# A change to a kernel

A Trainium2 kernel in raw Bass. Each change is traced through the code before it is run; then its result is given, and at the end why.

## The inputs

From the reference program:

~~~python
D_MODEL = 1024
BATCH = 1
SEQ = 256
DEPTH = 1
CTX_LEN = 256
GRID_W = 64
EPS = 1e-6
N_MOD = 6
GDN_HEADS = 8
GDN_HEAD_DIM = 128
GDN_WIDTH = GDN_HEADS * GDN_HEAD_DIM
GDN_CHUNK = 64
CONV_SIZE = 3
GLA_HEADS = 4
GLA_KEY_DIM = D_MODEL // 2
GLA_VALUE_DIM = D_MODEL
GLA_DK = GLA_KEY_DIM // GLA_HEADS
GLA_DV = GLA_VALUE_DIM // GLA_HEADS
GLA_GATE_RANK = 16
GLA_GATE_NORMALIZER = 16.0
GLA_CHUNK = 64
N_EXPERTS = 32
TOP_K = 4
D_EXPERT = D_MODEL
SWIGLU_LIMIT = 7.0
SWIGLU_ALPHA = 1.702
MOE_BLOCK = 128
IN_SPLITS = (GDN_WIDTH, GDN_WIDTH, GDN_WIDTH, GDN_WIDTH, 2 * GDN_HEADS, 2 * GDN_HEADS,
             GLA_KEY_DIM, GLA_KEY_DIM, GLA_VALUE_DIM, GLA_VALUE_DIM, 2 * GLA_GATE_RANK, 2 * D_MODEL)
D_IN = 4 * GDN_WIDTH + 4 * GDN_HEADS + 2 * GLA_KEY_DIM + 2 * GLA_VALUE_DIM + 2 * GLA_GATE_RANK + 2 * D_MODEL
F32 = jnp.float32
_first_inputs = first_inputs
_narrow_inputs = first_inputs
DEPTH_2 = 2
N_META = 16
A_HEAD_DIM = 64
A_W = D_MODEL // 2
IDX_HEADS = 8
def setup_inputs(seed=0):
    out = dict(first_inputs(seed))
    for name, value in second_inputs(seed + 1).items():
        if name != "x":
            out[name + "_2"] = value
    return out
def setup_inputs(seed=0):
    import zlib
    import numpy as np
    out = dict(_drawn_inputs(seed))
    spreads = {}
    factors = {'diff_lambda_2': 4.054}
    for name, (base, spread) in spreads.items():
        noise = np.random.default_rng([zlib.crc32(name.encode()), seed]).standard_normal(out[name].shape)
        drawn = base * np.exp(spread * noise) if base else spread * noise
        out[name] = jnp.asarray(drawn.astype(out[name].dtype))
    for name, factor in factors.items():
        out[name] = (out[name] * factor).astype(out[name].dtype)
    return out
~~~

## The kernel

This version passes the check below. Parts that the changes do not touch are left out, as marked.

~~~python
import contextlib
import math
import concourse.bass as bass
import numpy as np
from concourse import mybir
from concourse.alu_op_type import AluOpType as ALU
F32 = mybir.dt.float32
FR = mybir.dt.float32r
U32 = mybir.dt.uint32
ACT = mybir.ActivationFunctionType
AX = mybir.AxisListType
P = 128
D = 1024
KT = D // P
CTX, LAT = 256, 256
TOK = CTX + LAT
EPS = 1e-6
C = 64
NT = TOK // P
GDN_H, GLA_H = 8, 4
# ... lines 21 to 27 left out
COL_GQ, COL_GK, COL_GV, COL_RB, COL_LR, COL_GATE = 4128, 4640, 5152, 6176, 7200, 7232
# ... lines 29 to 32 left out
META = 16
# ... lines 34 to 37 left out
SLOTS = 64
# ... lines 39 to 45 left out
K_FOLD = K_SLOT + P
Q = P // 4
K_QUAD = K_FOLD + SLOTS
K_N = K_QUAD + Q
HP = P // 2
# ... lines 51 to 84 left out
        for lv in range(LEVELS - 1):
# ... lines 86 to 93 left out
    cs = np.stack([np.tile(np.cos(ang), (4, 1)), np.tile(np.sin(ang), (4, 1))], 1).astype(np.float32)
# ... lines 95 to 115 left out
    def wait(self, n=None):
# ... lines 117 to 123 left out
def stage(nc, names, held=()):
    with contextlib.ExitStack() as ctx:
        sems = [ctx.enter_context(nc.semaphore(n)) for n in names.split()]
        with nc.Block(no_gpsimd_drain=True) as block:
            yield (block, *sems)
        with nc.Block(no_gpsimd_drain=True) as block:
            every = [*sems, *held]
            @block.vector
            def _(dve):
                for s in every[0::4]:
                    dve.sem_clear(s)
            @block.scalar
            def _(act):
                for s in every[1::4]:
                    act.sem_clear(s)
            @block.tensor
            def _(pe):
                for s in every[2::4]:
                    pe.sem_clear(s)
            @block.sync
            def _(sp):
                for s in every[3::4]:
                    sp.sem_clear(s)
# ... lines 147 to 149 left out
        def _(dve):
            for s in sems[0::4]:
                dve.sem_clear(s)
        @block.scalar
        def _(act):
            for s in sems[1::4]:
                act.sem_clear(s)
        @block.tensor
        def _(pe):
            for s in sems[2::4]:
                pe.sem_clear(s)
        @block.sync
        def _(sp):
            for s in sems[3::4]:
                sp.sem_clear(s)
def rsqrt_stage(nc, tag, ps, src, tiles, n, width, ones, sq, rinv, mean_of, eps=EPS):
    with stage(nc, f"{tag}_sq {tag}_sum {tag}_var {tag}_std {tag}_inv") as (block, squared, summed, var, std, inv):
        @block.vector
        def _(dve):
            for k in range(tiles):
                dve.tensor_tensor(sq[:, k, :n], src(k), src(k), ALU.mult).then_inc(squared, 1)
            dve.wait_ge(summed, 1)
            dve.tensor_scalar(rinv, ps[:, :n], 1.0 / mean_of, eps, ALU.mult, ALU.add).then_inc(var, 1)
            dve.wait_ge(std, 1)
            dve.reciprocal(rinv, rinv).then_inc(inv, 1)
        @block.tensor
        def _(pe):
            for k in range(tiles):
                pe.wait_ge(squared, k + 1)
                ins = pe.matmul(ps[:, :n], ones, sq[:, k, :n], start=(k == 0), stop=(k == tiles - 1))
            ins.then_inc(summed, 1)
        @block.scalar
        def _(act):
            act.wait_ge(var, 1)
            act.activation(rinv, rinv, ACT.Sqrt).then_inc(std, 1)
def both_types(ctx, nc, name, shape):
    with nc.sbuf_tensor(name, shape, F32) as plain:
        pass
    return plain, ctx.enter_context(nc.sbuf_tensor(f"{name}_r", shape, FR))
class Split:
    def __init__(self, raw, lo, hi, xs):
        self.raw, self.lo, self.hi, self.xs = raw, lo, hi, xs
    @classmethod
    def alloc(cls, ctx, nc, name, n):
        raw, lo = both_types(ctx, nc, f"{name}_raw", [P, KT, 8 * P])
        hi = ctx.enter_context(nc.sbuf_tensor(f"{name}_hi", [P, RING_HI, 8 * P], FR))
        xs = ctx.enter_context(nc.sbuf_tensor(f"{name}_xs", [P, RING_HI, 2, n], FR))
        return cls(raw, lo, [hi[:, i, :] for i in range(RING_HI)], xs)
def split_project(nc, tag, ps, buf, wview, blocks, tiles, rhs, n, evac):
    cols = tiles * P
    raw, lo, hi, xs = buf.raw, buf.lo, buf.hi, buf.xs
# ... lines 201 to 203 left out
        def _(sp):
            with sp.Fori(0, blocks) as b:
                for k in range(KT):
                    sp.wait_ge(used, b * KT + (k + 1))
                    sp.dma_start(raw[:, k, :cols], wview(b, k)).then_inc(loaded[k], 16)
        @block.scalar
        def _(act):
            with act.Fori(0, blocks) as b:
                for k in range(KT):
                    act.wait_ge(loaded[k], b * 16 + 16)
                    act.wait_ge(used, b * KT + (k + 1 + KT - RING_HI))
                    act.activation(xs[:, k % RING_HI, 0, :n], rhs(b, k), ACT.Copy).then_inc(his, 1)
                    act.activation(hi[k % RING_HI][:, :cols], raw[:, k, :cols], ACT.Copy).then_inc(his, 1)
        @block.tensor
        def _(pe):
            pe.sem_inc(used, KT)
            with pe.Fori(0, blocks) as b:
                for k in range(KT):
                    pe.wait_ge(los, b * 2 * KT + 2 * (k + 1))
                    x_hi, x_lo = xs[:, k % RING_HI, 0, :n], xs[:, k % RING_HI, 1, :n]
                    for m in range(tiles):
                        w_hi = hi[k % RING_HI][:, m * P:(m + 1) * P]
                        w_lo = lo[:, k, m * P:(m + 1) * P]
                        if k == 0:
                            pe.wait_ge(taken, b * tiles + (m + 1))
                        pe.matmul(ps[m][:, :n], w_hi, x_hi, start=(k == 0), stop=False)
                        pe.matmul(ps[m][:, :n], w_hi, x_lo, start=False, stop=False)
                        ins = pe.matmul(ps[m][:, :n], w_lo, x_hi, start=False, stop=(k == KT - 1))
                        if k == KT - 1:
                            ins.then_inc(done, 1)
                    if k < KT - 1:
                        ins.then_inc(used, 1)
                pe.wait_ge(done, b * tiles + tiles)
                pe.sem_inc(used, 1)
# ... lines 238 to 262 left out
RING_HI = 4
# ... lines 264 to 266 left out
def build(nc, a, out):
    with contextlib.ExitStack() as ctx:
        def sb(name, shape, c=ctx, dt=F32):
            return c.enter_context(nc.sbuf_tensor(name, shape, dt))
        ps = Banks(ctx.enter_context(nc.psum_tensor("banks", [P, 8, 512], F32)))
        con = sb("con", [P, K_N])
        vec = sb("vec", [P, 8 * P])
        xT = sb("xT", [P, KT, LAT])
        modT = sb("modT", [P, 48, 2])
        metaT = sb("metaT", [P, KT, META])
# ... lines 277 to 297 stand in the diff
class First:
    def __init__(self, ctx, nc, hT_lo):
        def sb(name, shape, dt=F32):
            return ctx.enter_context(nc.sbuf_tensor(name, shape, dt))
        self.gcon = sb("gcon", [P, G_N])
        self.rowc = sb("rowc", [P, 2, 2 * GDN_H])
        with nc.sbuf_tensor("hot2", [32, 2 * T2], F32) as self.hot, nc.sbuf_tensor("rel2", [32, 12], F32) as self.rel:
            pass
        self.XT = sb("XT", [P, 2, 3 * P])
        with nc.sbuf_tensor("meta_tok", [META, D], F32) as self.meta:
            pass
        self.X = sb("X", [P, 2, NT, P])
# ... lines 310 to 315 stand in the diff
        self.hot_in = ctx.enter_context(nc.semaphore("ba_hot"))
        self.loaded = [ctx.enter_context(nc.semaphore(f"gdn_w{n}")) for n in range(4)]
    def load(self, sp, a, h, n):
# ... lines 319 to 325 stand in the diff
        stg = sb("stg", [P, 8, P])
        tokens = first.tokens
        allT = sb("allT", [P, KT, TOK])
# ... lines 329 to 334 stand in the diff
            (0, V_C, a["c"].rearrange("a (k p) -> (a k) p", p=P)),
# ... lines 336 to 354 left out
        mod_in = [ctx.enter_context(nc.semaphore(f"mod_in{k}")) for k in range(KT)]
        def quarter(g):
            return slice(g * Q, (g + 1) * Q)
        bmod = vec[:, V_BMOD:V_BMOD + 48]
        with stage(nc, "pre_rows pre_late pre_tok pre_con pre_t pre_late_t pre_k pre_e pre_late_e pre_tok_e mod_cs mod_latent mod_mm mod_row "
# ... lines 360 to 363 left out
            def _(sp):
                sp.dma_start(con[:, :], a["k_con"]).then_inc(con_in, 16)
                sp.dma_start(tokens[:, 0:2, :], a["ctx"].rearrange("a (t p) d -> p (a t) d", p=P)).then_inc(tok_in, 16)
                sp.dma_start(tokens[:, 2:4, :], a["x"].rearrange("a (t p) d -> p (a t) d", p=P)).then_inc(tok_in, 16)
                for k in range(KT):
                    sp.dma_start(ring[:, k, :], a["w_mod"][0][k * P:(k + 1) * P, 0:4 * 512]).then_inc(mod_in[k], 16)
                sp.dma_start(wba[:, :, :], a["w_in"][0, :, COL_BETA:COL_BETA + 32].rearrange("(k p) n -> p k n", p=P)).then_inc(wba_in, 16)
                for n in range(4):
                    first.load(sp, a, 0, n)
                for d, (al, dt) in enumerate((("a_log_f", "dt_bias_f"), ("a_log_b", "dt_bias_b"))):
                    for n, x in enumerate((al, dt)):
                        sp.dma_start(first.rowc[:, n, d * GDN_H:(d + 1) * GDN_H], a[x].broadcast_to([P, GDN_H])).then_inc(first.w_ready, 16)
                sp.dma_start(first.gcon[:, :], a["k_gdn"]).then_inc(first.w_ready, 16)
                sp.dma_start(first.hot[:, :], a["k_hot"]).then_inc(first.hot_in, 16)
                sp.dma_start(first.rel[:, :], a["rel_bias_2"]).then_inc(first.hot_in, 16)
                sp.dma_start(first.meta[:, :], a["meta_2"]).then_inc(first.hot_in, 16)
            @block.gpsimd
            def _(pool):
                pool.memset(pairs[:, :, :], 0.0).then_inc(latent, 1)
                pool.wait_ge(tok_v, KT)
                pool.tensor_copy(xT[:, :, :], allT[:, :, CTX:TOK]).then_inc(latent, 1)
            @block.scalar
            def _(act):
                for g, r, src in rows:
                    act.dma_start(stg[r:r + src.shape[0], g, :], src).then_inc(rows_in if g < 2 else late_in, 16)
                    if g == 1 and r == 16:
                        for half in range(2):
                            act.dma_start(stg[20:22, 1, half * 64:half * 64 + 64], a["diff_norm_2"]).then_inc(rows_in, 16)
                act.wait_ge(rows_v, 2)
                act.activation(cs[:, :, :], vec[:, V_C:V_C + 16].rearrange("p (s k) -> p k s", s=2), ACT.Silu)
                act.wait_ge(latent, 1)
                act.activation(pairs[:, :, 0:2], vec[:, V_C:V_C + 16].rearrange("p (s k) -> p k s", s=2), ACT.Silu).then_inc(cs_in, 1)
                act.preload_act_table(ACT.Sqrt)
                for k in range(KT):
                    act.wait_ge(tok_v, k + 1)
                    act.activation(sq[:, k, :], allT[:, k, :], ACT.Square).then_inc(squared, 1)
                act.wait_ge(var, 1)
                act.activation(rinv[:, :], rinv[:, :], ACT.Sqrt).then_inc(std, 1)
                act.wait_ge(gained, 2)
                act.wait_ge(scaled, KT)
                for k in range(KT):
                    act.activation(hT[:, k, CTX:TOK], allT[:, k, CTX:TOK], ACT.Identity, scale=gain[:, k, 0:1], bias=modT[:, k, 0:1])
# ... lines 406 to 443 left out
            def _(dve):
# ... lines 445 to 471 left out
                dve.tensor_scalar(gain[:, :, :], modT[:, KT:2 * KT, :], 1.0, None, ALU.add).then_inc(gained, 1)
                dve.wait_ge(gained, 1)
                dve.tensor_tensor(gain[:, :, :], gain[:, :, :],
                                  vec[:, V_MIX:V_MIX + KT].unsqueeze(2).broadcast_to([P, KT, 2]), ALU.mult).then_inc(gained, 1)
                dve.wait_ge(gained, 2)
# ... lines 477 to 483 stand in the diff
        def sb(name, shape):
            return ctx.enter_context(nc.sbuf_tensor(name, shape, F32))
        def sems(names):
            return [ctx.enter_context(nc.semaphore(f"gdn_{n}")) for n in names.split()]
        H2 = 2 * H
        brow = sb("brow2", [12, 2 * T2])
# ... lines 490 to 506 left out
        kT = sb("kT", [P, TOK])
        qT = sb("qT", [P, LAT])
        qg = sb("qg", [P, 2, LAT])
        att = sb("att", [P, 2, 2, P])
# ... lines 511 to 518 left out
        S = sb("S", [P, 2, 3, P])
# ... lines 520 to 523 left out
        gcon, hot, rel, meta, rowc, loaded, XT, X = first.gcon, first.hot, first.rel, first.meta, first.rowc, first.loaded, first.XT, first.X
        w_raw, w_lo, w_hi, hT_hi, hT_lo = first.w_raw, first.w_lo, first.w_hi, first.hT_hi, first.hT_lo
        w_ready, hot_in = first.w_ready, first.hot_in
# ... lines 527 to 530 left out
        def over(kind, d, h, ts=slice(0, NT)):
# ... lines 532 to 552 left out
        (k_mm, v_mm, q_mm, z_mm, k_tr, q_tr, v_tr, kT_mm, qT_mm, gram_mm, qk_mm, m_tr, x_mm, up_mm, w_mm, u_mm,
         ws_mm, su_mm, o_mm, f_tr) = sems(
            "k_mm v_mm q_mm z_mm k_tr q_tr v_tr kT_mm qT_mm gram_mm qk_mm m_tr x_mm up_mm w_mm u_mm ws_mm su_mm o_mm f_tr")
        (k_in, v_in, q_in, z_in, silu_k, silu_v, silu_q, silu_z, dec_ex, attd_ex, eg_ex, x_sb, w_sb, squared, std,
         v_sb, kT_sb, qT_sb, o_sb) = sems(
            "k_in v_in q_in z_in silu_k silu_v silu_q silu_z dec_ex attd_ex eg_ex x_sb w_sb squared std v_sb kT_sb qT_sb o_sb")
        (conv, m_v, tt_v, var_v, rin_v, k_v, q_v, on_v, vn_v, s_v, att_v, qg_v, y_v) = sems(
# ... lines 560 to 565 stand in the diff
        part = kT
        def quarter(g):
            return slice(g * Q, (g + 1) * Q)
        NL = LEVELS - 1
        K_AT = ((0, 1), (2, 3), (4,), (5,), (6,), (7,))
        def w_round(act, h, n):
            u = 4 * h + n
            act.wait_ge(loaded[n], 16 * (h + 1))
            if u >= W_HI:
                act.wait_ge((k_mm, v_mm, q_mm, z_mm)[(u - W_HI) % 4], (u - W_HI) // 4 + 1)
# ... lines 576 to 580 left out
        def project(pe, h, n, out, lo, ks):
            u = 4 * h + n
            for k in ks:
# ... lines 584 to 587 left out
                hi = w_hi[:, u % W_HI, k, :]
# ... lines 589 to 650 left out
        def qz_out(act, h):
            act.wait_ge(q_mm, h + 1)
            act.wait_ge(z_mm, h + 1)
            act.activation(padl[:, 2, 1:ROWS + 1, 1:GRID + 1], ps[6][:, 0:LAT].rearrange("p (r c) -> p r c", r=ROWS),
                           ACT.Copy).then_inc(q_in, 1)
            if h >= 3:
                act.wait_ge(y_v, h - 2)
            act.activation(za[:, h % 3, :], ps[6][:, LAT:TOK], ACT.Copy).then_inc(z_in, 1)
        (ba_sum, ba_sb, mm, on_act, on_dve, zeroed, rows, row_act, bias_mm, brow_v) = sems(
            "ba_sum ba_sb ba_mm ba_act ba_v ba_zero ba_row ba_ra ba_bias ba_brow")
        def row_of(pe, h, d, bank):
            for t in range(NT):
                ins = pe.matmul(bank[:, t * P:(t + 1) * P], la[:, t, d * H + h:d * H + h + 1].broadcast_to([P, P]),
                                gcon[:, G_INC + d * P:G_INC + (d + 1) * P], start=True, stop=True)
            ins.then_inc(rows, 1)
        def row_out(act, h, d, bank):
            act.wait_ge(rows, 2 * h + d + 1)
# ... lines 668 to 673 stand in the diff
            def gates_pe(pe):
                pe.wait_ge(wba_in, 16)
                for k in range(KT):
                    ins = pe.matmul(ps[3][quarter(k % 4), :], wba[:, k, :], hT[:, k, :], start=(k < 4), stop=(k >= 4))
                ins.then_inc(ba_sum, 1)
                pe.wait_ge(ba_sb, 1)
                for t in range(NT):
                    ins = pe.matmul(ps[0][:, t * Q:(t + 1) * Q], part[:, t * P:(t + 1) * P], con[:, K_QUAD:K_QUAD + Q], start=True, stop=True)
                ins.then_inc(mm, 1)
                project(pe, 0, 0, ps[6][:, :], 0, range(KT)).then_inc(k_mm, 1)
                pe.wait_ge(on_dve, 8)
                pe.wait_ge(w_ready, 80)
# ... lines 686 to 745 left out
            def gates_dve(dve):
# ... lines 747 to 794 left out
                for i in range(2):
                    dve.wait_ge(bias_mm, i + 1)
                    dve.tensor_copy(brow[:, i * T2:(i + 1) * T2], ps[i][0:12, 0:T2]).then_inc(brow_v, 1)
                dve.wait_ge(bias_mm, 3)
                dve.tensor_copy(metaT[:, :, :], ps[2][:, 0:KT * META].rearrange("p (k t) -> p k t", k=KT)).then_inc(brow_v, 1)
            @block.sync
            def _(sp):
                gates_sp(sp)
                for h in range(2, H):
                    for n, used in enumerate((k_mm, v_mm, q_mm, z_mm)):
                        sp.wait_ge(used, h)
                        first.load(sp, a, h, n)
                    i = 2 * (h - 2)
# ... lines 808 to 813 stand in the diff
                    for d in range(2):
# ... lines 815 to 828 left out
                for s in range(-1, H + 1):
                    if s == 0:
                        pe.wait_ge(brow_v, 3)
                    if live(s):
# ... lines 833 to 841 left out
                        for lv in range(1, LEVELS):
# ... lines 843 to 874 left out
                            for d in range(2):
                                pe.wait_ge(x_sb, 2 * NL * s + 2 * (lv - 1) + d + 1)
                                if last:
                                    for t in range(NT):
                                        at0 = (t // 2 + 1) * P + d * HP
# ... lines 880 to 882 left out
                                else:
                                    for t, g, b in TILES:
                                        at0 = t * (P + HP) + HP + g * HP
# ... lines 886 to 892 left out
                    if live(s):
                        for d in range(2):
# ... lines 895 to 901 left out
                            for t in range(NT):
# ... lines 903 to 908 stand in the diff
                            if n == 2 and live(s) and live(s + 2):
                                pe.wait_ge(row_act, 2 * (s + 2) + 2)
                            for t in range(lo, NT):
                                ins = pe.transpose(ps[b][:, (t - lo) * P:(t - lo + 1) * P], acc[:, n, t * P:(t + 1) * P], ident)
# ... lines 913 to 915 left out
                    for i in range(KT):
# ... lines 917 to 920 left out
                        if live(s):
                            if i in (0, 2, 4):
# ... lines 923 to 928 stand in the diff
                            ins = pe.transpose(ps[4][:, t * P:(t + 1) * P], ktok[:, t, :], ident)
                        ins.then_inc(kT_mm, 1)
                        pe.wait_ge(q_v, s + 2)
                        for t in range(2):
                            ins = pe.transpose(ps[7][:, t * P:(t + 1) * P], qtok[:, t, :], ident)
# ... lines 934 to 1057 left out
            def _(dve):
# ... lines 1059 to 1062 left out
                for s in range(-1, H + 1):
                    if live(s):
                        for lv in range(LEVELS):
# ... lines 1066 to 1078 left out
                            if lv == 0:
# ... lines 1080 to 1088 left out
                                for d in range(2):
                                    dve.tensor_tensor(qg[:, d, :], qT[:, :], eg[:, d, :], ALU.mult).then_inc(qg_v, 1)
                            if live(s + 1):
                                taps(dve, c, s + 1, shares[lv], shares[lv + 1])
                            if lv == NL and live(s + 2):
                                w_rest(dve, s + 2, 1)
# ... lines 1095 to 1101 stand in the diff
                    def new_rows(i):
                        if live(s):
# ... lines 1104 to 1123 left out
                    if live(s + 1) or live(s - 1):
# ... lines 1125 to 1128 left out
                            dve.tensor_scalar(nstd[:, 4:6], nsum[:, 4:6], float(P), P * EPS, ALU.mult, ALU.add)
                            ins = dve.tensor_scalar(nstd[:, 0:4], nsum[:, 0:4], EPS, None, ALU.add)
# ... lines 1131 to 1136 stand in the diff
                    if live(s + 2) and live(s):
                        w_rest(dve, s + 2, 2)
# ... lines 1139 to 1160 left out
                    if live(s - 1):
                        dve.wait_ge(f_tr, s)
# ... lines 1163 to 1168 stand in the diff
            def _(pool):
                gates_pool(pool)
                for s in range(-1, H - 1):
                    h = s + 1
                    pool.wait_ge(row_act, 2 * h + 2)
# ... lines 1174 to 1196 left out
                    if s < 0:
                        pool.wait_ge(on_act, 7)
                        pool.wait_ge(on_dve, 12)
# ... lines 1200 to 1207 left out
                        pool.tensor_tensor(kd[:, d, :, :], ktok[:, :, :], over(EREST, d, h), ALU.mult).then_inc(kd_p, 1)
        clear_all(nc, (k_mm, v_mm, q_mm, z_mm, k_tr, q_tr, v_tr, kT_mm, qT_mm, gram_mm, qk_mm, m_tr, x_mm, up_mm, w_mm, u_mm,
# ... lines 1210 to 1218 stand in the diff
    DV = 2 * P
# ... lines 1220 to 1243 stand in the diff
        otok = sb("lotok", [P, 2, DV])
# ... lines 1245 to 1251 stand in the diff
        def load_mod(sp, u):
            g, half = 4 + u // 2, u % 2
            sp.dma_start(mod_ring[:, u % 3], a["w_mod"][0][half * 4 * P:(half + 1) * 4 * P, g * 512:(g + 1) * 512]
# ... lines 1255 to 1300 stand in the diff
                def late(*units):
                    for u in units:
                        sp.wait_ge(mod_v, KT // 2 * (u - 2))
                        load_mod(sp, u)
                for u in range(3):
                    load_mod(sp, u)
                load_head(sp, 1)
                late(3, 4, 5)
                for h in range(GLA_H - 2):
                    sp.wait_ge(rb_mm, 2 * h + 2)
                    load_head(sp, h + 2)
                    late(*range(6 + 4 * h, 10 + 4 * h))
                late(14, 15)
# ... lines 1314 to 1325 stand in the diff
                        pe.wait_ge(z_v, 2 * h + 1)
                        for k in range(KT):
                            ins = pe.matmul(ps[6][:, 0:LAT], w[:, k, 0:P], hT[:, k, CTX:], start=(k == 0), stop=(k == KT - 1))
                        ins.then_inc(q_mm, 1)
                    elif part == 2:
                        pe.wait_ge(z_v, 2 * h + 2)
                        for k in range(KT):
                            ins = pe.matmul(ps[7][:, :], w[:, k, P:2 * P], hT[:, k, :], start=(k == 0), stop=(k == KT - 1))
# ... lines 1334 to 1430 left out
            def _(dve):
# ... lines 1432 to 1546 left out
                def norm(h, part):
# ... lines 1548 to 1553 left out
                    elif part == 1:
                        dve.wait_ge(sq_a, h + 1)
                        dve.tensor_scalar(oinv[:, :], osum[:, :], 1.0 / DV, EPS, ALU.mult, ALU.add).then_inc(var_v, 1)
                    elif part == 2:
                        dve.wait_ge(std_a, h + 1)
                        dve.reciprocal(oinv[:, :], oinv[:, :]).then_inc(inv_v, 1)
                        dve.wait_ge(inv_v, h + 1)
                        dve.tensor_tensor(otok[:, :, :], otok[:, :, :], oinv[:, :].unsqueeze(2).broadcast_to([P, 2, DV]),
                                          ALU.mult).then_inc(n_v, 1)
                    else:
                        dve.wait_ge(turn_mm, h + 1)
                        dve.wait_ge(silu_a, 2 * h + 2)
                        for e in range(2):
# ... lines 1567 to 1572 stand in the diff
                    for i in range(8):
                        if i < 7:
# ... lines 1575 to 1581 left out
                        elif i == 1:
                            dve.wait_ge(mod_mm, 1)
                            for n in range(2):
                                dve.tensor_copy(mod_ring[:, 0, n, :], ps[6 + n][:, :]).then_inc(mod_sb, 1)
                        elif i == 4:
                            dve.wait_ge(mod_mm, 2)
# ... lines 1588 to 1593 left out
            def _(act):
# ... lines 1595 to 1601 left out
                for h in range(GLA_H):
# ... lines 1603 to 1614 left out
                    for e in range(2):
                        act.wait_ge(rb_mm, 2 * h + e + 1)
                        if h >= 2:
                            act.wait_ge(y_v, h - 1)
                        act.activation(rb[:, h % 2, e, :], ps[6 + e][:, 0:LAT], ACT.Silu).then_inc(silu_a, 1)
                for h in range(GLA_H - 2, GLA_H):
                    root(h)
class Units:
    def __init__(self, ctx, nc, a):
        self.order = stream_order()
        self.w_gu, self.w_down = a["w_gu"][0], a["w_down"][0]
        self.raw = [ctx.enter_context(nc.sbuf_tensor(f"moe_raw{u}", [P, 16 * P], F32, side="right")) for u in range(EARLY_UNITS)]
        self.wr = ctx.enter_context(nc.sbuf_tensor("wr", [P, KT, E_N], F32, side="right"))
        self.br = ctx.enter_context(nc.sbuf_tensor("br", [P, E_N], F32, side="right"))
        self.wr_in = ctx.enter_context(nc.semaphore("r_w"))
        self.loaded = [ctx.enter_context(nc.semaphore(f"unit_in{u}")) for u in range(UNITS)]
    def load(self, sp, n):
        ph, e, q = self.order[n]
        w = self.w_down[e, q * 2 * P:(q + 1) * 2 * P, :] if ph == "d" else \
# ... lines 1634 to 1640 stand in the diff
    at_u = {key: n for n, key in enumerate(U)}
    done_b = {key: n for n, key in enumerate(BLOCKS)}
    phases = ("gate", "outa", "outb", "outm")
    xk = {(ph, k): p * KT + k for p, ph in enumerate(phases) for k in range(KT)}
    with contextlib.ExitStack() as ctx:
# ... lines 1646 to 1652 stand in the diff
        yb = sb("y_b", [P, KT, LAT])
        loads = " ".join(f"mg_in{u}" for u in range(RING))
        with stage(nc, "mg_his mg_los mg_used mg_xhi mg_xlo mg_done mg_taken mg_gated mg_yb " + loads) as \
                (block, his, los, used, x_hi, x_lo, done, taken, gated, yb_v, *loaded):
            def x_of(ph, k):
                return {"gate": hT[:, k, CTX:], "outa": yaT[:, k, :], "outb": ybT[:, k, :], "outm": y[:, k, :]}[ph]
# ... lines 1659 to 1663 left out
            def _(sp):
                for n, (ph, h, k) in enumerate(U):
                    if n >= RING:
                        sp.wait_ge(used, n - RING + 1)
                    w = {"gate": a["w_in"][0][:, COL_GATE:], "outa": a["w_out_a"][0], "outb": a["w_out_b"][0], "outm": a["w_out"][0]}[ph]
                    sp.dma_start(raw[n % RING][:, :], w[k * P:(k + 1) * P, h * W:(h + 1) * W]).then_inc(loaded[n % RING], 16)
                sp.dma_start(units.wr[:, :, :], a["w_router"][0].rearrange("(k p) n -> p k n", p=P)).then_inc(units.wr_in, 16)
                sp.dma_start(units.br[:, :], a["b_router"].broadcast_to([P, E_N])).then_inc(units.wr_in, 16)
                for n in range(EARLY_UNITS):
                    units.load(sp, n)
# ... lines 1674 to 1789 left out
        self.eng, self.sem, self.item, self.per, self.n = eng, sem, item, per, 0
# ... lines 1791 to 1796 left out
UNITS, OVER_UNITS, LATE_UNITS, EARLY_UNITS = 18, 12, 3, 6
# ... lines 1798 to 1808 left out
def experts(nc, a, ps, con, vec, xT, modT, ident, ones, units):
    RMAX = LAT // SLOTS
    NJ = RMAX * E_N
    order, raw, loaded = units.order, units.raw, units.loaded
    place = {unit: n for n, unit in enumerate(order)}
    w_gu, w_down = a["w_gu"][0], a["w_down"][0]
    with contextlib.ExitStack() as ctx:
        def sb(name, shape, dt=F32):
            return ctx.enter_context(nc.sbuf_tensor(name, shape, dt))
# ... lines 1818 to 1823 left out
        with contextlib.ExitStack() as early:
            def tmp(name, shape, dt=F32):
                return early.enter_context(nc.sbuf_tensor(name, shape, dt))
# ... lines 1827 to 1896 left out
        with stage(nc, names, held=[*loaded, wr_in]) as (block, hot, gath, x_out, used, gu_out, turned, t_free, glu, clip,
                                               sig, act_ready, slots, s_out, y_out, bd_in,
                                               r_squared, norm_sum, r_var, r_std, h_ready, logits, h_tok, exps, ranks, h_act,
                                               gate_t, on_dve, scat, o_hot, o_gath, o_x_out,
                                               o_used, o_gu_out, o_turned, o_t_free, o_glu, o_sig, o_act_ready,
                                               o_gcol, o_gt_mm, o_gt_out, o_y_out, o_sc_mm, o_added, o_act_v, o_squared, o_summed, o_var, o_settled, out_act,
# ... lines 1903 to 2244 left out
            def _(sp):
                sp.dma_start(bd, a["b_down"][0]).then_inc(bd_in, 16)
                for n in range(EARLY_UNITS, UNITS - LATE_UNITS):
                    units.load(sp, n)
                sp.wait_ge(on_dve, marks["end"])
                for n in range(UNITS - LATE_UNITS, UNITS):
                    units.load(sp, n)
                for n in range(UNITS, len(order)):
                    sp.wait_ge(used, n - UNITS + 1)
                    units.load(sp, n)
                some = flag_of(sp)
                sp.wait_ge(res, KT)
                further_sp(sp, some)
# ... lines 2258 to 2394 left out
QA, KA, VA, QI, QB, KB, VB, QC, KC, VC, GC = 0, 4, 8, 12, 16, 18, 20, 22, 24, 26, 28
# ... lines 2396 to 2415 left out
    first = l < DEPTH2 - 1
# ... lines 2417 to 2420 left out
    t, br, _, ms = group
# ... lines 2422 to 2461 left out
    exp_n, run = {}, 0
# ... lines 2463 to 2471 left out
    part = table([(l, i, h) for l in range(DEPTH2) for i, g in enumerate(GR[l]) for h in range(len(passes(g)))])
# ... lines 2473 to 2499 left out
        def sb(name, shape, dt=F32, c=ctx):
            return c.enter_context(nc.sbuf_tensor(name, shape, dt))
        hT = sb("h2", [P, KT, T2])
        big = sb("big2", [P, 4 * KT, T2])
        cat = sb("cat", [P, KT, T2])
        cs = sb("cs2", [P, 2, T2])
# ... lines 2506 to 2511 left out
        hi = [sb(f"w2_hi{u}", [P, UNIT2], FR) for u in range(HI2)]
# ... lines 2513 to 2516 left out
        at0 = sb("ret_at0", [META, 4, T2])
# ... lines 2518 to 2543 left out
        spare = [flat[:, VA * T2 + i * 512:VA * T2 + (i + 1) * 512] for i in range(4)] + \
            [flat[:, VB * T2:VB * T2 + 512], flat[:, VC * T2:VC * T2 + 512]]
        sq, fin = big[:, 0:KT, 0:LAT], big[:, KT:2 * KT, 0:LAT]
# ... lines 2547 to 3509 left out
~~~

## The check

Each version is built for the chip and then run in the instruction-level simulator with its race detector on. The run must end, and the outputs must be finite and agree with the reference within bounds. A version can fail by a data race, a semaphore race, a deadlock, NaN or inf, wrong values, a read of memory that it has not written, or a refusal by the build. The simulator fills memory that was never written with NaN and refuses most reads of bytes that still belong to an earlier tile. The race detector takes semaphore waits and drains, with what follows from them, as order. Queue order serves between TensorE's matmuls and transposes, except in the row-tile case below; on another engine it does not order a compute instruction's write after an earlier compute instruction's read, whatever the distance. It also counts as data races, when nothing orders them, two engines on one PSUM bank and 32-partition quadrant, reads included; two matmuls from different row tiles of one tiling mode into one bank and quadrant; and two Pool instructions in which different Q7 cores both read or both write the same 16 partitions, the cores being counted from each operand's start partition. A wait on an engine's compute instruction covers its earlier compute instructions. Most reads of SBUF or PSUM bytes last written under another tensor's name are refused, padding included.

## Change 1, to the kernel above

~~~diff
--- before.py
+++ after.py
@@ -277,21 +277,26 @@
         cs = sb("cs", [P, KT, 2])
         rows_stored = ctx.enter_context(nc.semaphore("bias_rows_stored"))
         wba_in = ctx.enter_context(nc.semaphore("wba_in"))
+        lr_in = ctx.enter_context(nc.semaphore("lr_in"))
+        head0_in = ctx.enter_context(nc.semaphore("gla_w0"))
         ident, ones = con[:, K_ID:K_ID + P], con[:, K_ONE:K_ONE + P]
         ring = ctx.enter_context(contextlib.ExitStack())
         with contextlib.ExitStack() as mix:
             hT, hT_lo = both_types(mix, nc, "hT", [P, KT, TOK])
             wba = sb("wba", [P, KT, 32], mix)
-            pairs = sb("mod_cs32", [P, KT, Q], mix)
+            wg = sb("wg", [3 * 16, GLA_H * P], mix)
+            with nc.sbuf_tensor("lrT", [3 * 16, TOK], F32) as lrT:
+                pass
+            spare = sb("mg_spare", [P, TOK], mix, FR)
             yaT = sb("yaT", [P, GDN_H, LAT], mix)
             with contextlib.ExitStack() as early:
                 first = First(early, nc, hT_lo)
-                prepare(nc, a, ps, con, vec, xT, modT, cs, pairs, hT, wba, wba_in, first, ident, ones)
-                gdn(nc, a, ps, con, vec, hT, yaT, metaT, wba, wba_in, first, rows_stored, ident, ones)
+                prepare(nc, a, ps, con, vec, xT, modT, cs, hT, wba, wba_in, first, ident, ones)
+                gdn(nc, a, ps, con, vec, hT, yaT, metaT, wba, wba_in, wg, lrT, lr_in, head0_in, first, rows_stored, ident, ones)
             ybT = sb("ybT", [P, KT, LAT], mix)
-            gla(nc, a, ps, con, vec, hT, ybT, modT, cs, ident, ones)
+            gla(nc, a, ps, con, vec, hT, ybT, modT, cs, wg, lrT, lr_in, first.head0, head0_in, ident, ones)
             units = Units(ring, nc, a)
-            merge(nc, a, ps, hT, yaT, ybT, xT, modT, units)
+            merge(nc, a, ps, hT, yaT, ybT, xT, modT, spare, units)
         experts(nc, a, ps, con, vec, xT, modT, ident, ones, units)
         ring.close()
         second(nc, a, ps, con, vec, xT, metaT, rows_stored, ident, ones, out)
@@ -310,6 +315,8 @@
         with nc.sbuf_tensor("tokens", [P, NT, D], F32) as self.tokens:
             pass
         self.hT_hi, self.hT_lo = sb("hT_hi", [P, KT, TOK], FR), hT_lo
+        with nc.sbuf_tensor("lw0", [P, KT, 6 * P], F32) as self.head0:
+            pass
         self.w_raw, self.w_lo = both_types(ctx, nc, "gdn_w", [P, 4, KT, P])
         self.w_hi = sb("gdn_w_hi", [P, W_HI, KT, P], FR)
         self.w_ready = ctx.enter_context(nc.semaphore("ba_w"))
@@ -319,7 +326,7 @@
         col = (COL_K, COL_V, COL_Q, COL_ZA)[n] + h * P
         sp.dma_start(self.w_raw[:, n, :, :], a["w_in"][0, :, col:col + P].rearrange("(k p) n -> p k n", p=P)).then_inc(self.loaded[n], 16)
 W_HI = 3
-def prepare(nc, a, ps, con, vec, xT, modT, cs, pairs, hT, wba, wba_in, first, ident, ones):
+def prepare(nc, a, ps, con, vec, xT, modT, cs, hT, wba, wba_in, first, ident, ones):
     with contextlib.ExitStack() as ctx:
         def sb(name, shape):
             return ctx.enter_context(nc.sbuf_tensor(name, shape, F32))
@@ -329,6 +336,7 @@
         sq = hT
         rinv = sb("rinv", [P, TOK])
         gain = sb("gain", [P, KT, 2])
+        pairs = sb("mod_cs32", [P, KT, Q])
         ring = sb("ring_mod", [P, KT, 4 * 512])
         sums = sb("mod_sums", [P, 512])
         rows = [
@@ -477,7 +485,7 @@
                 dve.wait_ge(scaled, KT)
                 for k in range(KT):
                     dve.tensor_scalar(hT[:, k, 0:CTX], allT[:, k, 0:CTX], gain[:, k, 1:2], modT[:, k, 1:2], ALU.mult, ALU.add)
-def gdn(nc, a, ps, con, vec, hT, yaT, metaT, wba, wba_in, first, rows_stored, ident, ones):
+def gdn(nc, a, ps, con, vec, hT, yaT, metaT, wba, wba_in, wg, lrT, lr_in, head0_in, first, rows_stored, ident, ones):
     w_in = a["w_in"]
     H = GDN_H
     with contextlib.ExitStack() as ctx:
@@ -560,6 +568,7 @@
             "conv m_v tt_v var_v rin_v k_v q_v on_v vn_v s_v att_v qg_v y_v")
         (dec_p, attd_p, inc_p, eye_p, vb_p, kbg_p, kd_p, diag_a) = sems("dec_p attd_p inc_p eye_p vb_p kbg_p kd_p diag_a")
         w_hi_a, w_lo_v, h_hi_a, h_lo_v = sems("w_hi_a w_lo_v h_hi_a h_lo_v")
+        h_back, lr_sum, lr_sb, lr_mm = sems("h_back lr_sum lr_sb lr_mm")
         c = Count(None, conv)
         def live(h):
             return 0 <= h < H
@@ -668,6 +677,10 @@
             act.activation(grow[:, d * H + h, :], bank[:, :], ACT.Copy).then_inc(row_act, 1)
         with nc.Block(no_gpsimd_drain=True) as block:
             def gates_sp(sp):
+                sp.wait_ge(ba_sum, 1)
+                sp.dma_start(wba[:, :, :], w_in[0, :, COL_LR:COL_LR + 32].rearrange("(k p) n -> p k n", p=P)).then_inc(lr_in, 16)
+                sp.dma_start(wg[0:16, :], a["gla_gate_w_f"][0]).then_inc(lr_in, 16)
+                sp.dma_start(wg[32:48, :], a["gla_gate_w_b"][0]).then_inc(lr_in, 16)
                 for n, used in enumerate((k_mm, v_mm, q_mm, z_mm)):
                     sp.wait_ge(used, 1)
                     first.load(sp, a, 1, n)
@@ -808,6 +821,9 @@
                     sp.wait_ge(brow_v, 2)
                     sp.dma_start(a["bias_rows"][:, i:i + 2, :].rearrange("p h s -> h p s"),
                                  brow[i:i + 2, :].unsqueeze(1).broadcast_to([2, P, 2 * T2])).then_inc(rows_stored, 16)
+                sp.wait_ge(z_mm, H)
+                load_head0(sp, w_in, first.head0, head0_in)
+                sp.wait_ge(rows_stored, 16 * (H - 2))
             @block.tensor
             def _(pe):
                 def step_ws(s, i):
@@ -903,6 +919,12 @@
                                 ins = pe.matmul(ps[2 + d][:, t * P:(t + 1) * P], Tt[:, d, t, :], vb[:, d, t, :],
                                                 start=(t == 0), stop=True, skip_group_check=True)
                             ins.then_inc(u_mm, 1)
+                    if s == H - 1:
+                        pe.wait_ge(lr_in, 48)
+                        pe.wait_ge(h_back, KT)
+                        for k in range(KT):
+                            ins = pe.matmul(ps[4][quarter(k % 4), :], wba[:, k, :], hT[:, k, :], start=(k < 4), stop=(k >= 4))
+                        ins.then_inc(lr_sum, 1)
                     if live(s + 1):
                         for n, b, tr, ready, lo in ((0, 4, k_tr, silu_k, 0), (2, 7, q_tr, silu_q, 2), (1, 5, v_tr, silu_v, 0)):
                             pe.wait_ge(ready, s + 2)
@@ -923,6 +945,11 @@
                                 step_up(s, i // 2)
                             elif i in (1, 3, 5):
                                 step_ws(s, i // 2 + 1)
+                    if s == H - 1:
+                        pe.wait_ge(lr_sb, 1)
+                        for d in range(2):
+                            pe.matmul(ps[5 + d][32 * d:32 * d + 16, :], con[:, K_QUAD + d * 16:K_QUAD + (d + 1) * 16], part[:, :],
+                                      start=True, stop=True).then_inc(lr_mm, 1)
                     if live(s + 1):
                         pe.wait_ge(k_v, s + 2)
                         for t in range(NT):
@@ -1095,7 +1122,7 @@
                             if s == H - 1:
                                 dve.wait_ge(z_mm, H)
                                 for k in ((lv,) if lv < LEVELS - 1 else range(lv, KT)):
-                                    dve.tensor_tensor(hT[:, k, :], hT_lo[:, k, :], hT_hi[:, k, :], ALU.add)
+                                    dve.tensor_tensor(hT[:, k, :], hT_lo[:, k, :], hT_hi[:, k, :], ALU.add).then_inc(h_back, 1)
                     elif s < 0:
                         for n in range(1, 3):
                             w_rest(dve, 1, n)
@@ -1131,6 +1158,9 @@
                         ins.then_inc(var_v, 1)
                     new_state(1)
                     new_rows(2)
+                    if s == H - 1:
+                        dve.wait_ge(lr_sum, 1)
+                        dve.tensor_copy(part[:, :], ps[4][:, :]).then_inc(lr_sb, 1)
                     if live(s + 1) or live(s - 1):
                         dve.wait_ge(std, s + 2)
                         dve.reciprocal(nrin[:, :], nstd[:, :]).then_inc(rin_v, 1)
@@ -1163,6 +1193,10 @@
                         dve.wait_ge(silu_z, s)
                         dve.scalar_tensor_tensor(yaT[:, s - 1, :], ps[0][:, LAT:TOK], vec[:, V_GDNN:V_GDNN + 1], za[:, (s - 1) % 3, :],
                                                  ALU.mult, ALU.mult).then_inc(y_v, 1)
+                    if s == H - 1:
+                        for d in range(2):
+                            dve.wait_ge(lr_mm, d + 1)
+                            dve.tensor_copy(lrT[32 * d:32 * d + 16, :], ps[5 + d][32 * d:32 * d + 16, :])
                     if live(s + 3):
                         w_rest(dve, s + 3, 0)
             @block.gpsimd
@@ -1210,9 +1244,13 @@
                        ws_mm, su_mm, o_mm, f_tr, k_in, v_in, q_in, z_in, silu_k, silu_v, silu_q, silu_z, dec_ex, attd_ex, eg_ex,
                        x_sb, w_sb, squared, std, v_sb, kT_sb, qT_sb, o_sb, conv, m_v, tt_v, var_v, rin_v, k_v, q_v, on_v,
                        vn_v, s_v, att_v, qg_v, y_v, dec_p, attd_p, inc_p, eye_p, vb_p, kbg_p, kd_p, diag_a, *loaded, w_hi_a, w_lo_v, h_hi_a, h_lo_v,
-                       ba_sum, ba_sb, mm, on_act, on_dve, zeroed, rows, row_act, bias_mm, brow_v, w_ready, hot_in))
+                       ba_sum, ba_sb, mm, on_act, on_dve, zeroed, rows, row_act, bias_mm, brow_v, w_ready, hot_in,
+                       h_back, lr_sum, lr_sb, lr_mm))
 CONV_OPS = 3 * 9 + 2 * 3
-def gla(nc, a, ps, con, vec, hT, ybT, modT, cs, ident, ones):
+def load_head0(sp, w_in, w, head0_in):
+    for at0, width, col in ((0, P, COL_GQ), (P, P, COL_GK), (2 * P, 2 * P, COL_GV), (4 * P, 2 * P, COL_RB)):
+        sp.dma_start(w[:, :, at0:at0 + width], w_in[0, :, col:col + width].rearrange("(k p) n -> p k n", p=P)).then_inc(head0_in, 16)
+def gla(nc, a, ps, con, vec, hT, ybT, modT, cs, wg, lrT, lr_in, head0, head0_in, ident, ones):
     w_in = a["w_in"]
     NC = TOK // C
     LC = CTX // C
@@ -1220,24 +1258,23 @@
     with contextlib.ExitStack() as ctx:
         def sb(name, shape):
             return ctx.enter_context(nc.sbuf_tensor(name, shape, F32))
-        wlr = sb("wlr", [P, KT, 32])
-        wg = sb("wg", [16, 2, GLA_H * P])
-        lrT = sb("lrT", [16, 2, TOK])
-        keep = sb("keep", [P, TOK])
-        wh = sb("wh", [P, 2, KT, 6 * P])
-        qT = sb("lqT", [P, LAT])
-        kT = sb("lkT", [P, TOK])
-        v = sb("lv", [P, 2, NT, DV])
-        rb = sb("rb", [P, 2, 2, LAT])
         z = sb("lz", [P, 2, TOK])
         lns = sb("lns", [P, 2, TOK])
         cum = sb("cum", [P, 2, NC, C])
+        keep = sb("keep", [P, TOK])
+        kT = sb("lkT", [P, TOK])
+        qT = sb("lqT", [P, LAT])
+        tot = sb("ltot", [P, NC])
+        gl = sb("lgl", [P, 2, 2, NC])
+        sb("lpad", [P, 224 - 5 * NC])
+        sb("lw0_held", [P, KT, 6 * P])
+        wh = [head0, sb("wh1", [P, KT, 6 * P])]
+        v = sb("lv", [P, 2, NT, DV])
+        rb = sb("rb", [P, 2, 2, LAT])
         e1 = sb("le1", [P, 2, LC, C])
         e2 = sb("le2", [P, 2, LC, C])
         e3 = sb("le3", [P, 2, 2, LC, C])
         e4 = sb("le4", [P, 2, NC, C])
-        gl = sb("lgl", [P, 2, 2, NC])
-        tot = sb("ltot", [P, NC])
         kd = sb("lkd", [P, 2, NT, P])
         att = sb("latt", [P, 2, 2, P])
         S = sb("lS", [P, 2, DV])
@@ -1245,7 +1282,7 @@
         sq = sb("lsq", [P, 2, DV])
         osum = sb("losum", [P, 2])
         oinv = sb("loinv", [P, 2])
-        loaded = [ctx.enter_context(nc.semaphore(f"gla_w{p}")) for p in range(2)]
+        loaded = [head0_in, ctx.enter_context(nc.semaphore("gla_w1"))]
         mod_ring = sb("mod_ring", [P, 3, KT // 2, 512])
         mod_sum = sb("mod_sum", [P, 8, 512])
         mod_in = [ctx.enter_context(nc.semaphore(f"mod_late{p}")) for p in range(3)]
@@ -1255,46 +1292,18 @@
                          .rearrange("(k p) n -> p k n", p=P)).then_inc(mod_in[u % 3], 16)
         def load_head(sp, h):
             for at0, width, col in ((0, P, COL_GQ), (P, P, COL_GK), (2 * P, DV, COL_GV), (4 * P, DV, COL_RB)):
-                sp.dma_start(wh[:, h % 2, :, at0:at0 + width], w_in[0, :, h * width + col:(h + 1) * width + col]
+                sp.dma_start(wh[h % 2][:, :, at0:at0 + width], w_in[0, :, h * width + col:(h + 1) * width + col]
                              .rearrange("(k p) n -> p k n", p=P)).then_inc(loaded[h % 2], 16)
-        part = sq[:, :, :].rearrange("p e t -> p (e t)")
-        with stage(nc, "lr_w lr_sum lr_sb lr_mm lr_v") as (block, w_ready, lr_sum, lr_sb, mm, on_dve):
-            @block.sync
-            def _(sp):
-                sp.dma_start(wlr[:, :, :], w_in[0, :, COL_LR:COL_LR + 32].rearrange("(k p) n -> p k n", p=P)).then_inc(w_ready, 16)
-                sp.dma_start(wg[:, 0, :], a["gla_gate_w_f"][0]).then_inc(w_ready, 16)
-                sp.dma_start(wg[:, 1, :], a["gla_gate_w_b"][0]).then_inc(w_ready, 16)
-                load_head(sp, 0)
-            @block.tensor
-            def _(pe):
-                pe.wait_ge(w_ready, 48)
-                for k in range(KT):
-                    ins = pe.matmul(ps[2][k % 4 * Q:(k % 4 + 1) * Q, :], wlr[:, k, :], hT[:, k, :], start=(k < 4), stop=(k >= 4))
-                ins.then_inc(lr_sum, 1)
-                pe.wait_ge(lr_sb, 1)
-                for d in range(2):
-                    pe.matmul(ps[d][0:16, :], con[:, K_QUAD + d * 16:K_QUAD + (d + 1) * 16], part, start=True, stop=True).then_inc(mm, 1)
-            @block.vector
-            def _(dve):
-                dve.memset(att[:, :, :, :], 0.0)
-                dve.memset(keep[:, :], 1.0).then_inc(on_dve, 1)
-                dve.wait_ge(on_dve, 1)
-                dve.memset(keep[:, :].rearrange("p (c i) -> p c i", i=C)[:, :, 0:1], 0.0)
-                dve.wait_ge(lr_sum, 1)
-                dve.tensor_copy(part, ps[2][:, :]).then_inc(lr_sb, 1)
-                for d in range(2):
-                    dve.wait_ge(mm, d + 1)
-                    dve.tensor_copy(lrT[:, d, :], ps[d][0:16, :])
         steps = [[(0, 0), (0, 1), (1, 0), (1, 1), (2, 0), (2, 1), (3, 0), (3, 1)],
                  [(1, 1), (1, 0), (0, 1), (0, 0), (3, 1), (3, 0), (2, 1), (2, 0)]]
         with stage(nc, "gla_gate_mm gla_q_mm gla_k_mm gla_v_mm gla_rb_mm gla_gram_mm gla_tr_mm gla_up0 gla_up1 gla_o_mm gla_turn_mm "
                        "gla_z_v gla_lns_v gla_zm_v gla_q_v gla_one_v gla_k_v gla_dz_v gla_z16_v gla_scan_v gla_tot_v gla_rev_v "
                        "gla_cum_v gla_vv gla_diff_v gla_e_v gla_kd_v gla_att_v gla_s0 gla_s1 gla_o_v gla_sq_a gla_var_v gla_inv_v "
-                       "gla_n_v gla_y_v gla_exp_a gla_ln_a gla_ex_a gla_silu_a gla_std_a gla_mod_v gla_mod_mm gla_mod_sb", held=loaded + mod_in) as \
+                       "gla_n_v gla_y_v gla_exp_a gla_ln_a gla_ex_a gla_silu_a gla_std_a gla_mod_v gla_mod_mm gla_mod_sb gla_kept", held=loaded + mod_in + [lr_in]) as \
                 (block, gate_mm, q_mm, k_mm, v_mm, rb_mm, gram_mm, tr_mm, up0, up1, o_mm, turn_mm,
                  z_v, lns_v, zm_v, q_v, one_v, k_v, dz_v, z16_v, scan_v, tot_v, rev_v,
                  cum_v, v_v, diff_v, e_v, kd_v, att_v, s0, s1, o_v, sq_a, var_v, inv_v,
-                 n_v, y_v, exp_a, ln_a, ex_a, silu_a, std_a, mod_v, mod_mm, mod_sb):
+                 n_v, y_v, exp_a, ln_a, ex_a, silu_a, std_a, mod_v, mod_mm, mod_sb, kept):
             ups, ss = (up0, up1), (s0, s1)
             @block.sync
             def _(sp):
@@ -1314,12 +1323,12 @@
             @block.tensor
             def _(pe):
                 def project(h, part):
-                    w = wh[:, h % 2, :, :]
+                    w = wh[h % 2]
                     if part == 0:
                         for d in range(2):
                             if h:
                                 pe.wait_ge(silu_a, 2 * (h - 1) + d + 1)
-                            pe.matmul(ps[6 + d][:, :], wg[:, d, h * P:(h + 1) * P], lrT[:, d, :],
+                            pe.matmul(ps[6 + d][:, :], wg[32 * d:32 * d + 16, h * P:(h + 1) * P], lrT[32 * d:32 * d + 16, :],
                                       start=True, stop=True).then_inc(gate_mm, 1)
                     elif part == 1:
                         pe.wait_ge(loaded[h % 2], 64 * (h // 2 + 1))
@@ -1567,6 +1576,10 @@
                             ins = dve.scalar_tensor_tensor(ybT[:, 2 * h + e, :], ps[4][:, e * LAT:(e + 1) * LAT],
                                                            vec[:, V_GLAN + e:V_GLAN + e + 1], rb[:, h % 2, e, :], ALU.mult, ALU.mult)
                         ins.then_inc(y_v, 1)
+                dve.memset(att[:, :, :, :], 0.0)
+                dve.memset(keep[:, :], 1.0).then_inc(kept, 1)
+                dve.wait_ge(kept, 1)
+                dve.memset(keep[:, :].rearrange("p (c i) -> p c i", i=C)[:, :, 0:1], 0.0)
                 for part in range(8):
                     decay(0, part)
                 for h in range(GLA_H):
@@ -1634,7 +1647,7 @@
             self.w_gu[e, q * 2 * P:(q + 1) * 2 * P, (ph == "u") * D:(ph == "u") * D + D]
         sp.dma_start(self.raw[n % UNITS][:, :].rearrange("p (k n) -> p k n", k=2),
                      w.rearrange("(k p) n -> p k n", p=P)).then_inc(self.loaded[n % UNITS], 16)
-def merge(nc, a, ps, hT, yaT, ybT, xT, modT, units):
+def merge(nc, a, ps, hT, yaT, ybT, xT, modT, spare, units):
     W, RING, HIS = 4 * P, 12, 8
     BLOCKS = [("gate", h) for h in range(4)] + [(ph, h) for ph in ("outa", "outb", "outm") for h in range(2)]
     U = [(ph, h, k) for ph, h in BLOCKS for k in range(KT)]
@@ -1646,7 +1659,7 @@
         def sb(name, shape, dt=F32):
             return ctx.enter_context(nc.sbuf_tensor(name, shape, dt))
         raw, rest = zip(*(both_types(ctx, nc, f"mg_raw{u}", [P, W]) for u in range(RING)))
-        hi = [sb(f"mg_hi{u}", [P, W], FR) for u in range(HIS)]
+        hi = [sb(f"mg_hi{u}", [P, W], FR) for u in range(HIS - 1)] + [spare]
         xs = [sb(f"mg_xs{i}", [P, KT, 2, LAT], FR) for i in range(2)]
         ga = sb("gate_ab", [P, 2 * KT, LAT])
         y = sb("y_mix", [P, KT, LAT])
~~~

### Trace

1. The hunks, in order.
- `build`: new semaphores `lr_in`, `head0_in`. `pairs` leaves `mix`. New `wg` [48, 512], `lrT` [48, 512] (opened and closed at once), `spare` = `mg_spare` [128, 512] FR, allocated next.
- `First`: `head0` = `lw0` [128, 8, 768], opened and closed, placed after `hT_hi`, before `gdn_w`.
- `prepare`: signature; `pairs` is allocated locally.
- `gdn`: signature; semaphores `h_back lr_sum lr_sb lr_mm`.
- `gates_sp`: waits `ba_sum`, reloads `wba` from `COL_LR`, loads `wg[0:16]`, `wg[32:48]`; three increments of `lr_in`.
- SP tail: waits `z_mm >= H`, `load_head0`, waits `rows_stored >= 96`.
- PE at s = 7: eight matmuls into `ps[4]` quarters; two into `ps[5][0:16]`, `ps[6][32:48]`.
- DVE at s = 7: `h_back` increments, copy `ps[4]` to `part`, copies to `lrT`.
- `clear_all`: four more semaphores. New `load_head0`.
- `gla`: allocations reordered, `lpad`, `lw0_held`, `wh = [head0, wh1]`, `loaded[0] = head0_in`, the `lr_` stage removed, `kept` added, gate matmuls at partitions 32·d, memsets moved.
- `merge`: `hi[7] = spare`.

2. `wba` reload. Its only printed reader before the reload is `gates_pe`, whose last matmul on `wba` increments `ba_sum`; the PSUM page of the Trainium skill states that matmuls complete in program order. `sp.wait_ge(ba_sum, 1)` therefore closes the write after read. PE waits `lr_in >= 48`, the full count of three DMAs, so the wait is unambiguous. The `gla` reads of `wg` follow that wait on PE.

3. `h_back`. At s = 7, k takes lv for lv < LEVELS-1, then `range(lv, KT)`, so every k from 0 to 7 occurs once and the count is 8 = `KT`. These adds sit inside the DVE level loop and need `z_mm >= 8`. With `w_rest(dve, s + 2, …)` and `row_act` at `s + 2`, projections run two heads ahead, and the wait on `z_mm` is unchanged. PE waits `h_back` after `u_mm`, past the level loop, so no cycle appears.

4. Does the matmul group into `ps[4]` collide with an earlier reader? Bank 4 takes the `k_tr` transposes, `kT_mm`, and possibly unprinted users. The last `kT_mm` is at s = 6 (`live(s + 1)`), evacuated by ACT with `kT_sb`. The DVE line `qg = qT * eg` and the chain `gram_mm`, `x_sb` of head 7 depend on `kT`, and PE waits `x_sb` up to `2 * NL * 7 + …` before `u_mm`. That covers earlier ACT instructions, provided the ACT order in lines 934 to 1057 has `kT_sb` first; those lines are left out. Whether `step_ws`/`step_up` (814 to 828) use bank 4 is also left out. The flags are sound: k = 0..3 start quarters 0..3, k = 4..7 accumulate, and groups in different quadrants are independent.

5. `part = kT` is overwritten by `dve.tensor_copy(part, ps[4])` at s = 7. Readers of `kT` for head 7 on PE (gram, qk) precede the `lr_sum` matmul, which DVE waits on. A DVE reader of `kT` is not printed. No `kT_mm` evacuation follows, since `live(8)` is false. PE reads `part` after `lr_sb`.

6. Deadlock test. DVE waits `lr_sum` after `new_rows(2)`; PE posts it before the `for i in range(KT)` loop. PE waits `lr_sb` after that loop, whose steps at i = 0..5 need DVE work up to `new_rows`/`new_state` calls. A later DVE call such as `new_state(2)` needs PE steps inside the loop, which do not wait on `lr_sb`. DVE waits `lr_mm` after `f_tr >= 7`. If `f_tr` for head 6 is issued after the new PE wait, it needs `lr_sb`, posted earlier on DVE than the `f_tr` wait. No cycle forms.

7. `ps[5]` and `ps[6]` writes. `ps[6]` was read by `qz_out(act, 7)`; `ps[5]` by the `v_sb` evacuation of head 7 at s = 6. Head 7's `u_mm` needs `vb`, hence `v_sb`; `x_sb` waits on ACT come later than both in head order. Whether the state steps of s = 7 use banks 5 or 6 is in lines left out. Operands: `lhsT` is [128, 16], `part` [128, 512], output starts at partition 0 or 32, a legal column tile. The copies to `lrT` keep partitions 0 and 32 on both sides.

8. `lrT` aliases `mg_spare`. Both are 2048 bytes per partition at the same address. DVE writes rows 0:16 and 32:48 as `lrT`; `gla` reads the same rows as `lrT`. In `merge`, `hi[7]` is a rounding target, written as `mg_spare` before the matmuls read it, as for the other `hi` slots. `W` = 512 = `TOK`, so the shape fits.

9. `lw0` in `gdn`. It spans 8·768·4 = 24576 bytes from the start of `gdn_w` (16384 bytes) into `gdn_w_hi` slots 0 and 1 (4096 each). Is the DMA ordered after all users? `z_mm >= 8` is the last projection, unit u = 31, which read `w_lo` and `w_hi` after ACT's rounding and DVE's `w_rest`; earlier units precede it on each engine. The last `first.load` DMAs were waited through `loaded`. Closed by `sp.wait_ge(z_mm, H)`.

10. `lw0` in `gla`: does `lw0_held` start at the same address? In `First`, `hot2`, `rel2`, `meta_tok` and `tokens` are closed. Kept before `lw0`: `gcon` (G_N·4, left out), `rowc` 128, `XT` 3072, `X` 4096, `hT_hi` 16384: 23680 + 4·G_N. In `gla`: `ybT` 8192, `lz` 4096, `lns` 4096, `cum` 4096, `keep` 2048, `lkT` 2048, `lqT` 1024, `ltot` 32, `lgl` 128, `lpad` (224-40)·4 = 736: 26496. Equality needs G_N = 704 = 5.5·128. `G_N` is left out, so the match cannot be confirmed; a mismatch could put `gl` or `wh1` over head 0's weights.

11. `head0_in`. Four DMAs give 64; h = 0 waits 64·1, h = 2 waits 128 after `load_head(sp, 2)`, itself behind `rb_mm >= 2`. It is absent from `gdn`'s `clear_all` and cleared through `held=loaded`. `lr_in` is cleared there too, after its one wait. `rows_stored`: h = 2..7 gives six DMAs, 96, the full count; the later waiter in `second` sees the same value.

12. The gate matmuls in `gla` now use row tiles 0 and 32, K = 16. The TensorE and PSUM pages of the Trainium skill forbid different row tiles on one bank at once; d = 0 writes bank 6 and d = 1 bank 7, and across heads each bank keeps its row tile. The next writers, full-array matmuls, wait `z_v`. At h ≥ 1 `silu_a` orders them after the earlier `rb` groups.

13. Removed stage. Its waits: `w_ready` (now `lr_in`), `on_dve` (now `kept`), `lr_sum`, `lr_sb`, `mm` (moved), and the block boundary. `lrT` copies carry no increment but end before `gdn`'s block boundary, as do `gdn`'s readers of the bytes `keep` and `att` reuse. The second `keep` memset has no increment; its reader in `decay` and the `att` writers are left out. `decay(0, 0)` begins with waits on `gate_mm`, and a read after write on DVE without a covering wait remains a possible race.

14. Weighing. No printed line yields a certain fault. Possible ones, in order met: a bank 4, 5 or 6 conflict at s = 7, the `lw0` address match, the uncovered memsets. The riskiest new access is the `lw0` DMA over `gdn_w`, closed by `sp.wait_ge(z_mm, H)`. The forecast is a pass, with a data race as the likeliest alternative.

Verdict before the run: it passes the check (chance of passing: 60 in 100).

### Result

The version passed the check. It also gave the right result on a Trainium2 chip.

## Why change 1 passed

A near version failed with a data race:

~~~text
RaceCondition: Single-core race (core 0)
WRITE(wh1) without proper synchronization with prior op READ(brow2) that updates bias_rows_stored to 96, but this WRITE only waited on bias_rows_stored >= 0. Both are SDMA packets (numbered per (queue, engine) ring, over the whole run, in the order their producers registered them): prior is packets on HWDGE queue of SP (qSPDynamicHW) engines 0,1 (#60 on engine 0); current is packets on HWDGE queue of SP (qSPDynamicHW) engines 0,1,2,3,4,5,6,7,8,9,10,11,12,13,14,15 (#68 on engine 0): the two DMAs spray these bytes over their engines differently (or the simulator does not know which engine moves  [cut]
[cut]
~~~

From that version to this one:

~~~diff
--- before.py
+++ after.py
@@ -824,4 +824,5 @@
                 sp.wait_ge(z_mm, H)
                 load_head0(sp, w_in, first.head0, head0_in)
+                sp.wait_ge(rows_stored, 16 * (H - 2))
             @block.tensor
             def _(pe):
~~~

The weak place is SBUF reuse across the end of `gdn`. The six `bias_rows` stores read `brow` (`brow2`) by DMA and increment `rows_stored`. `gla` then places `wh1` on those bytes and fills it with `load_head(sp, 1)`, which has no wait of its own.

The line that holds is `sp.wait_ge(rows_stored, 16 * (H - 2))`: h = 2..7, 6 × 16 = 96, the full count.

Without it, the near version's message names the pair: WRITE(wh1) against READ(brow2), waiting on 0 instead of 96. The block boundary did not order that DMA read.

The rule comes from the Trainium skill, "DMA: Bandwidth & Descriptors": nothing orders DMAs across the 16 engines, and the full completion count gives order. The message agrees. The store has an outer dim of 2 and runs on engines 0,1, while the load runs on all 16.

The stores also stand in the earlier kernel without this wait. Their likely protection (not run) was the removed `lr_` stage. Its 128-partition `wlr` DMA followed them on SP, and `pe.wait_ge(w_ready, 48)` came before `load_head(sp, 1)`. That page states that a later descriptor's completion on a queue and engine means the earlier reads there are done.

The trace in hindsight. The forecast was right, but the trace missed the risk that the near run shows. Step 11 counted 96 correctly but never asked what the wait guards. Step 13 missed the likely order that the removed stage gave over the `brow` stores. Step 14 ranked `lw0` riskiest; step 9 closed it soundly.

Step 12 is false in "The TensorE and PSUM pages … forbid": only the PSUM page states that rule. Step 4 is also false in saying that the `qg` line depends on `kT`: the printed line reads `qT` and `eg`.

Steps 3 to 7, 10 and 13 rested partly on left-out lines. The pass settles, for the check, banks 4 to 6, the `lw0` address match and the memsets; none of these faults showed.

To carry over. When a change removes a stage or reorders allocations, list the DMAs that may still be reading SBUF when the earlier block ends. Check that the full completion count, or that of a later DMA on the same queue and engines, is waited on before another DMA writes those bytes, even from the same queue when the two use different engines.
